# A change to a kernel

A Trainium2 kernel in raw Bass. Each change is traced through the code before it is run; then its result is given, and at the end why.

## The inputs

From the reference program:

~~~python
D_MODEL = 1024
BATCH = 1
SEQ = 256
DEPTH = 2
ROPE_THETA = 10000.0
EPS = 1e-6
LN_EPS = 1e-5
MLA_H = 8
MLA_NOPE = 64
MLA_ROPE = 32
MLA_V = 64
Q_LORA = 256
KV_LORA = 128
ATTN_BLOCK = 128
GDN_H = 4
GDN_DK = 128
GDN_DV = 128
CONV_W = 4
GDN_CHUNK = 64
ML_H = 4
ML_DK = 64
ML_DV = 128
ML_CHUNK = 64
SWA_H = 8
SWA_KV = 2
SWA_D = 64
WINDOW = 128
N_EXPERTS = 64
N_GROUPS = 8
TOPK_GROUPS = 4
TOP_K = 8
D_EXPERT = 256
D_SHARED = 256
ROUTED_SCALE = 2.5
DISPATCH_BLOCK = 128
DN_ALPHA = (2 * DEPTH) ** 0.25
DN_BETA = (8 * DEPTH) ** -0.25
EV_SIZES = (Q_LORA, KV_LORA + MLA_ROPE, GDN_H * GDN_DK, GDN_H * GDN_DK, GDN_H * GDN_DV, GDN_H, GDN_H, GDN_H * GDN_DV)
OD_SIZES = (ML_H * ML_DK, ML_H * ML_DK, ML_H * ML_DV, ML_H, ML_H, ML_H * ML_DV, SWA_H * SWA_D, SWA_KV * SWA_D, SWA_KV * SWA_D)
EV_IN = sum(EV_SIZES)
OD_IN = sum(OD_SIZES)
EV_MIX = MLA_H * MLA_V + GDN_H * GDN_DV
OD_MIX = ML_H * ML_DV + SWA_H * SWA_D
kernel_name = "hybrid_mla_gdn_mlstm_swa_moe_deepnorm"
~~~

The reference program's inputs, by name, type and shape:

~~~text
x: float32 [1, 256, 1024]
positions: int32 [1, 256]
ev_w_in: float32 [1, 1024, 2472]
mla_q_norm: float32 [1, 256]
mla_w_qb: float32 [1, 256, 768]
mla_kv_norm: float32 [1, 128]
mla_w_kvb: float32 [1, 128, 1024]
gdn_conv: float32 [1, 4, 1536]
gdn_a_log: float32 [1, 4]
gdn_dt_bias: float32 [1, 4]
gdn_norm: float32 [1, 128]
ev_w_out: float32 [1, 1024, 1024]
od_w_in: float32 [1, 1024, 2312]
mlstm_b_i: float32 [1, 4]
mlstm_b_f: float32 [1, 4]
mlstm_norm: float32 [1, 512]
swa_sinks: float32 [1, 8]
od_w_out: float32 [1, 1024, 1024]
ln1_g: float32 [2, 1024]
ln1_b: float32 [2, 1024]
router_w: float32 [2, 1024, 64]
router_b: float32 [2, 64]
moe_w_gate: float32 [2, 64, 1024, 256]
moe_w_up: float32 [2, 64, 1024, 256]
moe_w_down: float32 [2, 64, 256, 1024]
shared_w_gate: float32 [2, 1024, 256]
shared_w_up: float32 [2, 1024, 256]
shared_w_down: float32 [2, 256, 1024]
ln2_g: float32 [2, 1024]
ln2_b: float32 [2, 1024]
~~~

## The kernel

This version passes the check below. Parts that the changes do not touch are left out, as marked.

~~~python
from contextlib import ExitStack
import numpy as np
import concourse.bass as bass
from concourse import mybir
F32 = mybir.dt.float32
BF16 = mybir.dt.bfloat16
F32R = mybir.dt.float32r
I32 = mybir.dt.int32
ALU = mybir.AluOpType
ACT = mybir.ActivationFunctionType
AX = mybir.AxisListType
P = 128
D = 1024
S = 256
NT = S // P
KD = D // P
HALF = KD // 2
BANK = 512
N_EXP = 64
# ... lines 20 to 23 left out
FE = 256
KF = FE // P
CAPACITY = 32
# ... lines 27 to 30 left out
MAX_OVER = 64
# ... lines 32 to 36 left out
QUADS = N_EXP // 8
# ... lines 38 to 51 left out
QUARTER = P // 4
CONV_W = 4
LH, LK, LV = 4, 64, 128
# ... lines 55 to 65 left out
def semaphore_groups(made, prefixes):
    return [named(**{n[len(p) + 1:]: sem for n, sem in made.items() if n.startswith(p + "_")}) for p in prefixes]
# ... lines 68 to 73 left out
def zeroed(nc, made):
    numbers = sorted(sem.num for sem in made.values())
    first = numbers[0]
    for i, n in enumerate(numbers):
        if i + 1 == len(numbers) or numbers[i + 1] != n + 1:
            nc.gpsimd.sem_clear(range(first, n + 1))
            first = numbers[i + 1] if i + 1 < len(numbers) else 0
class Chain:
    def __init__(self, eng, sem):
        self.eng, self.sem, self.n = eng, sem, 0
    def __call__(self, instruction):
        self.n += 1
        instruction.then_inc(self.sem, 1)
        self.eng.wait_ge(self.sem, self.n)
def over(ap, axis, n):
    v = ap.unsqueeze(axis)
    shape = list(v.shape)
    shape[axis] = n
    return v.to_broadcast(shape)
def persistent(ctx, nc):
# ... lines 94 to 106 stand in the diff
    k.upto = sb("upto", [P, P])
    k.no_later = sb("no_later", [P, 2 * P])
    k.no_later_T = sb("no_later_T", [P, P])
    k.off_strict = sb("off_strict", [P, P])
    k.block8 = sb("block8", [P, P])
# ... lines 112 to 166 left out
def gain_centred(nc, k, w, t, centre, op):
    return nc.vector.scalar_tensor_tensor(w.resid[:, t, :], w.resid[:, t, :], centre, k.ln[:, 0, :], op, ALU.mult)
def scale_shifted(nc, k, w, t):
    return nc.vector.scalar_tensor_tensor(k.x[:, t, :], w.resid[:, t, :], w.rstd[:, t:t + 1], k.ln[:, 1, :], ALU.mult, ALU.add)
# ... lines 171 to 174 left out
EXPERT_SEMAPHORES = dict(
    experts="router gu0a gu0b gu1a gu1b dn0 dn1 dn_first dn_norm dn_tokens",
    moe="mixed variance1 root1 normed1 tables shared_w shared_wd xT_psum xT dve x_high parts logits scores selected places "
            "table_sb table_dram "
            "table_back shared_up shared_h shared_silu shared_hT_psum shared_hT "
            "match early_match early_gather early_xsel match_bf quad_gates slot_gates gates_read silu h up up_half gather_a gather_b xsel_a xsel_b turned turned_sb "
            "gates matchT half_combined match_turned high low down combined "
            "y_ready sums0 squared0 variance root resid1 centred1 act_ln normed stored eps")
def load_up_half(sp, k, d, layer, par, pair, half, sem):
    sp.dma_start(k.w_up[2 * par + half][:].rearrange("p a k f -> p (a k f)").unsqueeze(1),
                 d.moe_up[layer, bass.ds(pair, 1), :, half].rearrange("i p e n -> p i (e n)")).then_inc(sem, 16)
def load_up_single(sp, k, d, layer, place, pair, which, half, sem):
    own = slice(place * KD * FE, (place + 1) * KD * FE)
    sp.dma_start(k.w_up[2 + half][:].rearrange("p a k f -> p (a k f)")[:, own].unsqueeze(1).unsqueeze(1),
                 d.moe_up[layer, bass.ds(pair, 1), :, half, bass.ds(which, 1)].rearrange("i p e n -> p i e n")).then_inc(sem, 16)
def load_down_half(sp, place, d, layer, double, half, sem):
    sp.dma_start(place.rearrange("p e j n -> p (e j n)").unsqueeze(1),
                 d.moe_down[layer, bass.ds(double, 1), half].rearrange("i p e n -> p i (e n)")).then_inc(sem, 16)
def load_down_part(sp, place, d, layer, double, half, part, sem):
    sp.dma_start(place.rearrange("p e j n -> p (e j n)").unsqueeze(1),
                 d.moe_down[layer, bass.ds(double, 1), half, :, 2 * part:2 * part + 2].rearrange("i p e n -> p i (e n)")
                 ).then_inc(sem, 16)
def load_down_single(sp, place, d, layer, double, half, which, sem):
    sp.dma_start(place[:, :, half * BANK:(half + 1) * BANK],
                 d.moe_down[layer, bass.ds(double, 1), half, :, bass.ds(which, 1)].rearrange("i p e (j n) -> p (i e j) n", j=KF)
                 ).then_inc(sem, 16)
def down_ring(k, half):
    return k.w_down_both[:, 2 * half:2 * half + 2].rearrange("p e j n -> p (e j n)").rearrange("p (e j n) -> p e j n", e=4, j=KF)
def load_early_experts(sp, k, d, layer, x, places_0_1_free):
    sp.dma_start(k.router_w[:], d.router_w[layer].rearrange("(k p) e -> p k e", k=KD)).then_inc(x.router, 16)
    sp.dma_start(k.router_b[:], d.router_b[layer:layer + 1].to_broadcast([P, N_EXP])).then_inc(x.router, 16)
# ... lines 206 to 208 left out
    load_down_half(sp, down_ring(k, 0), d, layer, 1, 0, x.dn0)
def output_and_experts(nc, k, d, layer, x, s, border, chunks, mixer, out=None, fetch_next=None):
# ... lines 211 to 213 left out
    def sb(name, shape, dt=F32):
        nonlocal end
        place, size = end, int(np.prod(shape[1:])) * (2 if dt is BF16 else 4)
        end += -(-size // 32) * 32
        assert end <= SHARED_OFFSET
        return at(name, shape, dt, place)
    w1 = named(**layer_norm_tiles(lambda n, sh: sb(f"mix_{n}", sh), at("mix_resid", [P, NT, D], F32, RESID_OFFSET)))
    w = named(**layer_norm_tiles(sb, at("resid", [P, NT, D], F32, RESID_OFFSET)))
# ... lines 222 to 227 left out
    shared_w = mixer.shared_w if layer else at("shared_weights", [P, 2, KD, FE], F32, SHARED_OFFSET - 8 * KF * D)
    high = at("out_high", [P, D], F32R, SHARED_OFFSET)
    low = at("out_low", [P, D], F32R, SHARED_OFFSET + 4 * D)
    shared_wd = k.mixT[:].rearrange("p (j c) t -> p j (c t)", j=KF)
# ... lines 232 to 234 left out
    hT = at("hT", [P, 2, KF * P], F32, end)
# ... lines 236 to 249 left out
    place = sb("place", [P, NT, N_EXP])
    sh = sb("shared_h", [P, NT, FE])
    ssilu = sb("shared_silu", [P, NT, FE])
    shT = sb("shared_hT", [P, NT, KF, P])
    count = sb("expert_tokens", [MAX_OVER, NT, N_EXP])
# ... lines 255 to 259 left out
    table = sb("table", [MAX_OVER, 4])
    table_i = sb("table_i", [MAX_OVER, 4], I32)
    matchT = sb("matchT", [P, 4, P], F32R)
    assert end <= SHARED_OFFSET - 8 * KF * D
    back_i = at("back_i", [P, MAX_OVER, 4], I32, SHARED_OFFSET + 15 * D)
# ... lines 265 to 272 stand in the diff
    shared_bank = (1, 7)
    def looped(q):
        return not isinstance(q, int)
    def up_bank(i):
        return 6 - i % 2
# ... lines 278 to 286 left out
        half = k.w_up[2 * par + kk // HALF][:].rearrange("p a k f -> p (a k f)")
        return half.rearrange("p (e a k f) -> p e a k f", e=2, a=2, k=HALF)[:, e, :, kk % HALF, :]
    def pe_up(half, par, i, bank, landed, by_tiles=False):
        nc.tensor.wait_ge(gu[par][half], landed)
        for kk in range(half * HALF, (half + 1) * HALF):
            if by_tiles and kk % 2 == 0:
                nc.tensor.wait_ge((s.xsel_a, s.xsel_b)[kk // 2 % 2], 2 * (kk // 4) + 2)
            for e in range(2):
                own = (2 * i + e) * SLOTS
                last = nc.tensor.matmul(k.psum[e * SLOTS:(e + 1) * SLOTS, bank, :], xsel[:, kk, own:own + SLOTS],
                                        up_view(par, e, kk), start=kk == 0, stop=kk == KD - 1)
        return last
    def pe_gather(taken, matched, chunks):
        pe_wait = nc.tensor.wait_ge
        pe_wait(s.match, matched)
        for kk in chunks:
            if kk >= 3:
                pe_wait((s.xsel_a, s.xsel_b)[(kk - 3) % 2], taken + (kk - 3) // 2 + 1)
            for t in range(NT):
                cols = slice(t * 8 * CAPACITY, (t + 1) * 8 * CAPACITY)
                for part in (x_high, x_low):
                    last = nc.tensor.matmul(k.psum[:, gather_bank[kk], cols], part[:, t, kk, :],
                                            match[:, t].rearrange("p e s -> p (e s)"), start=part is x_high, stop=part is x_low)
# ... lines 310 to 314 left out
    def pe_first_gather(t, j):
        for c in range(2):
            cols = slice(c * 8 * CAPACITY, (c + 1) * 8 * CAPACITY)
            for part in (x_high, x_low):
                last = nc.tensor.matmul(k.psum[:, first_bank[j], cols], part[:, t, 2 * j + c, :],
                                        match[:, t].rearrange("p e s -> p (e s)"), start=part is x_high, stop=part is x_low)
        return last
    def pe_gather_two(bank):
        for c in range(4):
            for t in range(NT):
                cols = slice(c * P + t * 2 * CAPACITY, c * P + (t + 1) * 2 * CAPACITY)
                for part in (x_high, x_low):
                    last = nc.tensor.matmul(k.psum[:, bank, cols], part[:, t, 4 * (bank - 4) + c, :],
                                            match[:, t, 0:2, :].rearrange("p e s -> p (e s)"), start=part is x_high,
                                            stop=part is x_low)
        return last
    def two_filled(first):
        return [xsel[:, first:first + 4, 0:P].rearrange("p c (e t s) -> p c t e s", e=2, t=NT)[:, :, t] for t in range(NT)]
# ... lines 333 to 342 left out
    def pe_turn(bank):
        for j in range(KF):
            last = nc.tensor.transpose(k.psum[:, bank, j * P:(j + 1) * P], h[:, j * P:(j + 1) * P], k.ident[:])
        return last
    def pe_turn_match(bank):
        for double in range(2):
            for t in range(NT):
                n = 2 * double + t
                last = nc.tensor.matmul(k.psum[:, bank, n * P:(n + 1) * P],
                                        match_bf[:, t, 4 * double:4 * double + 4].rearrange("p e s -> p (e s)"),
                                        k.ident_bf[:], start=True, stop=True)
        return last
    def pe_unit(places, n):
        for j in range(KF):
            for e in range(4):
                own = j * P + e % 2 * SLOTS + n % 2 * CAPACITY
                last = nc.tensor.matmul(k.psum[e * CAPACITY:(e + 1) * CAPACITY, unit_bank[n], :],
                                        hT[:, e // 2, own:own + CAPACITY], places[e][:, j, :], start=j == 0, stop=j == KF - 1)
        return last
    def pe_combine(double, half, t, begin=False):
        for o in (high, low):
            last = nc.tensor.matmul(k.psum[:, 2 * t + half, :], matchT[:, 2 * double + t, :], o[:, t * BANK:(t + 1) * BANK],
                                    start=begin and o is high, stop=True, skip_group_check=True)
# ... lines 366 to 372 left out
    def pe_pass_down(places, half, bank):
        for j in range(KF):
            for e in range(2):
                last = nc.tensor.matmul(k.psum[e * SLOTS:(e + 1) * SLOTS, bank, :], hT[:, 0, j * P + e * SLOTS:j * P + (e + 1) * SLOTS],
                                        places[e][:, j, half * BANK:(half + 1) * BANK],
                                        start=j == 0, stop=j == KF - 1)
        return last
    def pe_pass_combine(step):
        for o in (high, low):
            for t in range(NT):
                for half in range(2):
                    e = half if step == 0 else 1 - half
                    rows = slice((e * NT + t) * CAPACITY, (e * NT + t + 1) * CAPACITY)
                    last = nc.tensor.matmul(k.psum[:, 2 * t + half, :], matchT[rows, 0, :], o[rows, half * BANK:(half + 1) * BANK],
# ... lines 387 to 390 left out
    dn = [x.dn0, x.dn1]
    def sync(sp):
        mixer.sync(sp)
        mixer.over(sp)
        if layer == 0:
            sp.dma_start(shared_w[:].rearrange("p a k f -> p (a k f)"), d.shared_up[layer]).then_inc(s.shared_w, 16)
        load_down_half(sp, first_down[:], d, layer, 0, 0, x.dn_first)
# ... lines 398 to 401 left out
        sp.wait_ge(s.normed1, NT)
        load_down_part(sp, norm_down, d, layer, 1, 1, 0, x.dn_norm)
        sp.wait_ge(s.xT_psum, 2 * NT)
        sp.wait_ge(s.parts, NT)
        load_down_part(sp, token_down, d, layer, 1, 1, 1, x.dn_tokens)
# ... lines 407 to 445 stand in the diff
            sp.wait_ge(s.combined, UNITS)
            with sp.Fori(0, (n_over + 1) // 2) as i:
                experts = [sp.value_load(k.over_dram[bass.ds(2 * i + j, 1), 0:1], min_val=0,
                                         max_val=N_EXP - 1) for j in range(2)]
                sp.wait_ge(s.combined, i + UNITS + 1)
                for j, e in enumerate(experts):
# ... lines 452 to 455 left out
        if fetch_next is not None:
            fetch_next(sp)
        if out is not None:
# ... lines 459 to 463 left out
    def tensor(pe):
# ... lines 465 to 467 left out
        for t in range(NT):
            mixer.mixed_tile(pe, t)
            for half in range(2):
                output_product(nc, k, t, half, chunks, begin=False).then_inc(s.mixed, 1)
# ... lines 472 to 485 left out
        def shared_up(t, rows):
            for kk in rows:
                last = nc.tensor.matmul(k.psum[:, shared_bank[t], :], k.xT[:, kk, t * P:(t + 1) * P], shared_w[:, :, kk, :],
                                        start=kk == 0, stop=kk == KD - 1)
            return last
        def places(t):
            pe.wait_ge(s.selected, t + 1)
            nc.tensor.matmul(k.psum[:, 3 * t, N_EXP:2 * N_EXP], k.before_bf[:], sel_bf[:, t, :], start=True, stop=True
                             ).then_inc(s.places, 1)
# ... lines 495 to 498 left out
        shared_up(0, range(0, 2))
        turn_x(1)
        logits(1)
        places(0)
        shared_up(0, range(2, 4))
# ... lines 504 to 507 left out
        places(1)
        nc.tensor.matmul(k.psum[0:MAX_OVER, 0, 2 * N_EXP:(2 + NT) * N_EXP], k.ones_bf[:, 0:MAX_OVER],
                         sel_bf[:].rearrange("p t e -> p (t e)"), start=True, stop=True).then_inc(s.places, 1)
        shared_up(0, range(4, 5))
# ... lines 512 to 516 left out
        def shared_down(t, half):
            for j in range(KF):
                nc.tensor.matmul(k.psum[:, 2 * t + half, :], shT[:, t, j, :], shared_wd[:, j, half * BANK:(half + 1) * BANK],
                                 start=False, stop=True, skip_group_check=True)
        def shared_turn():
            pe.wait_ge(s.shared_h, NT)
            for t in range(NT):
                for j in range(KF):
                    last = nc.tensor.transpose(k.psum[:, 7, (t * KF + j) * P:(t * KF + j + 1) * P], sh[:, t, j * P:(j + 1) * P],
                                               k.ident[:])
# ... lines 527 to 536 stand in the diff
        def next_gathered(q):
            pe.wait_ge(s.low, 8 * q + 4)
            pe.wait_ge(s.turned_sb, 4 * q + 3)
            pe_gather(4 * (q + 1), q + 2, range(KD))
            pe.wait_ge(s.quad_gates, q + 2)
            pe.wait_ge(s.match_bf, q + 2)
            pe.wait_ge(s.xsel_b, 4 * q + 7)
            pe_slot_gates().then_inc(s.slot_gates, 1)
        def combine(q, double, n, begin=False):
# ... lines 546 to 566 stand in the diff
            pe.wait_ge(s.quad_gates, 1)
            pe.wait_ge(s.match_bf, 1)
            pe_slot_gates().then_inc(s.slot_gates, 1)
            pe_turn_match(4).then_inc(s.match_turned, 1)
            up(0, 1, 0)
            turn(0, 0)
            up(0, 1, 1)
            pe.wait_ge(s.turned_sb, 1)
            up(0, 2, 0)
# ... lines 576 to 600 stand in the diff
            up(q, 1, 1)
            pe.wait_ge(s.turned_sb, 4 * q + 1)
            up(q, 2, 0)
            turn(q, 1)
# ... lines 605 to 611 stand in the diff
                with pe.If(q == SHARED_DOWN):
                    pe.wait_ge(s.shared_wd, 16)
                    pe.wait_ge(s.shared_hT, 1)
# ... lines 615 to 621 stand in the diff
            up(q, 3, 1)
# ... lines 623 to 636 stand in the diff
        first_quad()
        with pe.Fori(1, QUADS - 1) as q:
            quad(q)
        pe.wait_ge(s.table_dram, 16)
        n_over = pe.value_load(k.over_dram[0:1, 2:3], min_val=0, max_val=MAX_OVER)
        quad(QUADS - 1, final=True)
        for n in (2, 3):
            combine(QUADS - 1, 1, n)
        with pe.If(n_over > 0):
            nc.tensor.transpose(k.psum[:, 6, 0:P], k.ident[:], k.ident[:]).then_inc(s.combined, 1)
            with pe.Fori(0, (n_over + 1) // 2) as i:
                pe.wait_ge(s.match_bf, 2 * i + QUADS + 2)
# ... lines 649 to 651 left out
                pe.wait_ge(s.xsel_a, i + 4 * QUADS + 1)
                pe.wait_ge(s.xsel_b, i + 4 * QUADS + 1)
                pe.wait_ge(gu[1][0], 128 * i + 16 * (PAIRS // 2) + 128)
                pe_up(0, 1, 0, 6, 16 * (PAIRS // 2)).then_inc(s.up_half, 1)
                pe_up(1, 1, 0, 6, 16 * (PAIRS // 2)).then_inc(s.up, 1)
# ... lines 657 to 661 left out
                pe_pass_down(k.w_down[2:4], 1, 7).then_inc(s.down, 1)
# ... lines 663 to 665 left out
                pe_pass_combine(1).then_inc(s.combined, 1)
            nc.tensor.transpose(k.psum[:, 6, 0:P], k.ident[:], k.ident[:]).then_inc(s.y_ready, 1)
    def scalar(act):
# ... lines 669 to 696 left out
        def shared_silu(t):
            act.wait_ge(s.shared_up, t + 1)
            nc.scalar.activation(ssilu[:, t, :], k.psum[:, shared_bank[t], 0:FE], ACT.Silu).then_inc(s.shared_silu, 1)
        def take_selected(taken):
            for c in range(KD // 2):
                act.wait_ge(s.gather_a, taken + c + 1)
                nc.scalar.copy(filled(2 * c), gathered(2 * c)).then_inc(s.xsel_a, 1)
# ... lines 704 to 706 left out
        for j in (0, 2):
            act.wait_ge(s.gather_a, j + 2)
            nc.scalar.copy(first_filled(j, 1), first_gathered(j)).then_inc(s.xsel_a, 2)
        def take_silu(p, i):
            act.wait_ge(s.up, p + 1)
            nc.scalar.activation(silu[:], up_ps(i)[:, 0:FE], ACT.Silu).then_inc(s.silu, 1)
        def take_turned(p, i):
            act.wait_ge(s.turned, p + 1)
            nc.scalar.copy(hT[:, i % 2, :], up_ps(i)[:, 0:FE]).then_inc(s.turned_sb, 1)
# ... lines 716 to 757 stand in the diff
        act.wait_ge(s.table_dram, 16)
        n_over = act.value_load(k.over_dram[0:1, 2:3], min_val=0, max_val=MAX_OVER)
        with act.If(n_over > 0):
            act.dma_start(back_i[:].rearrange("p b c -> p (b c)"),
                          k.over_dram.rearrange("b c -> (b c)").unsqueeze(0).to_broadcast([P, MAX_OVER * 4])
                          ).then_inc(s.table_back, 16)
            with act.Fori(0, (n_over + 1) // 2) as i:
                act.wait_ge(s.gather_a, i + 4 * QUADS + 1)
                for to, of in zip(two_filled(0), two_gathered(4)):
                    last = nc.scalar.copy(to, of)
                last.then_inc(s.xsel_a, 1)
                act.wait_ge(s.up, i + PAIRS + 1)
# ... lines 770 to 772 left out
                nc.scalar.copy(matchT[:, 0, :], k.psum[:, 5, 0:P]).then_inc(s.turned_sb, 1)
                act.wait_ge(s.down, i + UNITS + 1)
# ... lines 775 to 783 left out
        nc.scalar.activation(w.root[:, 0:1], w.squares0[:], ACT.Sqrt, scale=1.0 / D, bias=w.ln_eps[:, 0:1]).then_inc(s.root, 1)
        if out is not None:
# ... lines 786 to 788 left out
            nc.scalar.activation(w.off_mean[:], w.total[:], ACT.Copy, scale=-1.0 / D).then_inc(s.centred1, 1)
# ... lines 790 to 793 left out
            nc.scalar.activation(w.root[:, 1:2], w.squares[:], ACT.Sqrt, scale=1.0 / D, bias=w.ln_eps[:, 0:1]).then_inc(s.root, 1)
# ... lines 795 to 799 left out
    def gpsimd(pool):
# ... lines 801 to 805 left out
        with pool.Fori(1, QUADS) as q:
            pool.wait_ge(s.slot_gates, q)
            gates_of(q)
        pool.wait_ge(s.quad_gates, QUADS)
        for quarter in range(1, P // QUARTER):
            pool.wait_ge(s.tables, 31 + quarter)
            nc.gpsimd.tensor_copy(k.ln[quarter * QUARTER:(quarter + 1) * QUARTER], k.ln[0:QUARTER]).then_inc(s.tables, 1)
        pool.wait_ge(s.tables, 31 + P // QUARTER)
# ... lines 814 to 816 left out
    def vector(dve):
# ... lines 818 to 847 left out
        def shared_h(t):
            dve.wait_ge(s.shared_silu, t + 1)
            nc.vector.tensor_tensor(sh[:, t, :], ssilu[:, t, :], k.psum[:, shared_bank[t], FE:2 * FE],
                                    ALU.mult).then_inc(s.shared_h, 1)
# ... lines 852 to 864 left out
        def place_of(t):
            dve.wait_ge(s.places, t + 1)
            step(nc.vector.scalar_tensor_tensor(place[:, t, :], k.psum[:, 3 * t, N_EXP:2 * N_EXP], 1.0, sel[:, t, :],
                                                ALU.add, ALU.mult))
        def first_match(t, done):
            nc.vector.tensor_tensor(match[:, t], over(k.slot_no[:], 1, 8), over(place[:, t, 0:8], 2, CAPACITY),
# ... lines 871 to 881 left out
        def match_matrix(q):
            slot = over(over(k.slot_no[:], 1, 8), 1, NT)
            places = over(place[:, :, 0:8] if q is None else place[:, :, bass.ds(8 * q, 8)], 3, CAPACITY)
            if q is not None:
                nc.vector.tensor_tensor(match[:], slot, places, ALU.is_equal).then_inc(s.match, 1)
            nc.vector.tensor_tensor(match_bf[:], slot, places, ALU.is_equal).then_inc(s.match_bf, 1)
        def take_selected(taken, c):
            dve.wait_ge(s.gather_b, taken + c + 1)
            nc.vector.tensor_copy(filled(2 * c + 1), gathered(2 * c + 1)).then_inc(s.xsel_b, 1)
        def read_slot_gates():
            nc.vector.tensor_reduce(slot_gate[:], k.psum[:, 7, 0:12].rearrange("p (j c) -> p j c", j=4), AX.X,
                                    ALU.add).then_inc(s.gates_read, 1)
        def first_selected(j):
            dve.wait_ge(s.gather_b, j + 1)
            nc.vector.tensor_copy(first_filled(j, 1), first_gathered(j)).then_inc(s.xsel_b, 2)
# ... lines 897 to 911 left out
        def overflow_table():
            dve.wait_ge(s.places, NT + 1)
            step(nc.vector.tensor_copy(flat(count[:]), k.psum[0:MAX_OVER, 0, 2 * N_EXP:(2 + NT) * N_EXP]))
            step(nc.vector.tensor_scalar(over1[:], count[:], CAPACITY + 0.5, None, ALU.is_gt))
            for n in range(2, P // CAPACITY):
                step(nc.vector.tensor_scalar(over2[:], count[:], n * CAPACITY + 0.5, None, ALU.is_gt))
# ... lines 918 to 930 left out
            step(nc.vector.tensor_scalar(table[:, 0:1], table[:, 0:1], N_EXP - 1.0, None, ALU.min))
            nc.vector.tensor_copy(table_i[:], table[:]).then_inc(s.table_sb, 1)
        def gated_h(q, i):
            dve.wait_ge(s.silu, 4 * q + i + 1)
            if i == 0:
# ... lines 936 to 945 stand in the diff
            gated_h(q, 3)
            if not final:
                for c in range(KD // 2):
                    take_selected(4 * (q + 1), c)
# ... lines 950 to 970 stand in the diff
                with dve.If(q == SHARED_UP):
                    dve.wait_ge(s.shared_hT_psum, 1)
                    nc.vector.tensor_copy(shT[:].rearrange("p t j c -> p (t j c)"), k.psum[:, 7, :]).then_inc(s.shared_hT, 1)
        gated_h(0, 0)
# ... lines 975 to 989 stand in the diff
        quad(QUADS - 1, final=True)
        dve.wait_ge(s.table_dram, 16)
        n_over = dve.value_load(k.over_dram[0:1, 2:3], min_val=0, max_val=MAX_OVER)
        with dve.If(n_over > 0):
            dve.wait_ge(s.table_back, 16)
            nc.vector.tensor_copy(back[:], back_i[:]).then_inc(s.gates, 1)
            dve.wait_ge(s.gates, 2)
            dve.wait_ge(s.combined, UNITS + 1)
            slot = over(k.slot_no[:], 1, NT)
            with dve.Fori(0, (n_over + 1) // 2) as i:
                experts = [dve.value_load(k.over_dram[bass.ds(2 * i + j, 1), 0:1], min_val=0,
                                          max_val=N_EXP - 1) for j in range(2)]
                dve.wait_ge(s.combined, i + UNITS + 1)
                for j, e in enumerate(experts):
                    nc.vector.tensor_scalar(shifted[:, :, j], place[:, :, bass.ds(e, 1)].rearrange("p t o -> p (t o)"),
                                            back[:, bass.ds(2 * i + j, 1), 1], None, ALU.subtract
                                            ).then_inc(s.match, 1)
                    dve.wait_ge(s.match, 4 * i + 2 * j + QUADS + 1)
# ... lines 1008 to 1010 left out
                    dve.wait_ge(s.match, 4 * i + 2 * j + QUADS + 2)
                    nc.vector.tensor_copy(quad_gates[:, :, j, :], gate_parts[:, :, bass.ds(e, 1), :].rearrange("p t o c -> p t (o c)")
                                          ).then_inc(s.match_bf, 1)
                dve.wait_ge(s.gather_a, i + 4 * QUADS + 1)
                nc.vector.tensor_reduce(slot_gate[:, 0:1], k.psum[:, 7, 0:3], AX.X, ALU.add).then_inc(s.gates_read, 1)
                for to, of in zip(two_filled(4), two_gathered(5)):
                    last = nc.vector.tensor_copy(to, of)
                last.then_inc(s.xsel_b, 1)
                dve.wait_ge(s.silu, i + PAIRS + 1)
                dve.wait_ge(s.gates_read, i + QUADS + 1)
# ... lines 1021 to 1026 left out
        dve.wait_ge(s.tables, 32 + P // QUARTER - 1)
        for half in range(2):
            cols = slice(half * BANK, (half + 1) * BANK)
            dve.wait_ge(s.combined, UNITS - 3 + 2 * half)
            step(nc.vector.scalar_tensor_tensor(w.resid[:, 0, cols], k.x[:, 0, cols], ALPHA, k.psum[:, half, :], ALU.mult, ALU.add,
                                                accum_out=w.sums0[:, half:half + 1]))
        nc.vector.tensor_scalar(w.off_mean0[:], w.sums0[:, 0:1], w.sums0[:, 1:2], -1.0 / D, ALU.add, ALU.mult).then_inc(s.sums0, 1)
        dve.wait_ge(s.sums0, 1)
        def residual1():
            for half in range(2):
                dve.wait_ge(s.combined, UNITS - 2 + 2 * half)
                residual(nc, k, w, 1, half).then_inc(s.resid1, 1)
        if out is not None:
            residual1()
        centred0 = xsel[:, 2:4, :].rearrange("p a b -> p (a b)")
        step(nc.vector.scalar_tensor_tensor(centred0, w.resid[:, 0, :], w.off_mean0[:, 0:1], k.ln[:, 0, :], ALU.add, ALU.mult))
        dve.wait_ge(s.root, 1)
        step(nc.vector.reciprocal(w.rstd[:, 0:1], w.root[:, 0:1]))
        nc.vector.scalar_tensor_tensor(k.x[:, 0, :], centred0, w.rstd[:, 0:1], k.ln[:, 1, :], ALU.mult, ALU.add).then_inc(s.normed, 1)
        if out is None:
            for half in range(2):
                dve.wait_ge(s.combined, UNITS - 2 + 2 * half)
# ... lines 1049 to 1058 left out
        if out is None:
            scale_shifted(nc, k, w, 1).then_inc(s.normed, 1)
        else:
            for half in range(2):
                part = slice(half * BANK, (half + 1) * BANK)
                nc.vector.scalar_tensor_tensor(k.x[:, 1, part], w.resid[:, 1, part], w.rstd[:, 1:2], k.ln[:, 1, part], ALU.mult,
# ... lines 1065 to 1089 left out
def channel_chunk(nc, k, c, place):
    w = columns_of(k, 1 + c // GH)
    for kk in range(KD):
        last = nc.tensor.matmul(place, w[:, kk, (c % GH) * P:(c % GH + 1) * P], k.xT[:, kk, :],
# ... lines 1094 to 1105 left out
def even_first_loads(sp, k, d, first):
    xT, w0 = k.xT[:].rearrange("p k t -> p (k t)"), latent_columns(k)
    for quarter, here in enumerate((first.in_0, first.in_1, first.in_2, first.in_3)):
# ... lines 1109 to 1113 left out
def attention_tensor(nc, pe, s, k, a, meanwhile=None):
    for t in range(NT):
# ... lines 1116 to 1127 left out
        if meanwhile is not None:
            meanwhile(t)
        for half in range(2):
# ... lines 1131 to 1138 left out
        for half in range(2):
# ... lines 1140 to 1148 left out
def attention_scalar(nc, act, s, k, a, meanwhile=None):
    for t in range(NT):
# ... lines 1151 to 1155 left out
        if a.sinks is not None:
            act.wait_ge(s.sunk, t + 1)
            nc.scalar.activation(a.sunk[:], a.sunk[:], ACT.Exp).then_inc(s.sink_exp, 1)
        if meanwhile is not None:
            meanwhile(t)
        for half in range(2):
# ... lines 1162 to 1166 left out
def attention_vector(nc, dve, step, s, k, a, meanwhile=None):
    for t in range(NT):
        keys = (t + 1) * P
        for b in range(4):
# ... lines 1171 to 1173 left out
            first, other = a.in_bank[b]
            nc.vector.tensor_tensor(a.pr[:, first:other + 1:other - first, 0:keys],
# ... lines 1176 to 1185 left out
        for half in range(2):
# ... lines 1187 to 1197 left out
        for half in range(2):
# ... lines 1199 to 1231 left out
def even_mixer(nc, k, d, e, first, x, border, s, m, g):
# ... lines 1233 to 1326 left out
    def sync(sp):
# ... lines 1328 to 1330 left out
        sp.dma_start(e.a_log[:], d.gdn_a_log.to_broadcast([P, GH])).then_inc(k.s_gdn_w, 16)
        sp.dma_start(e.dt_bias[:], d.gdn_dt_bias.to_broadcast([P, GH])).then_inc(k.s_gdn_w, 16)
        for i, sem in enumerate((s.w1, s.w2, k.s_gv_w)):
            sp.dma_start(slot(1 + i), d.ev_columns[i]).then_inc(sem, 16)
# ... lines 1335 to 1338 left out
        sp.dma_start(k.x[:], d.x.rearrange("b (t p) n -> p (b t) n", p=P)).then_inc(first.x, 16)
        sp.dma_start(e.o_gain[:], d.gdn_norm.to_broadcast([P, GD])).then_inc(k.s_gain, 16)
        for i, src in enumerate((d.ln1_g, d.ln1_b)):
            sp.dma_start(k.ln[:, i, :], src[0:1].to_broadcast([P, D])).then_inc(k.s_out_w, 16)
        for half, (used, n) in enumerate(((s.g_psum, QK_CHUNKS), (s.g_psum, G_CHUNKS))):
            sp.wait_ge(used, n)
# ... lines 1345 to 1348 left out
    def tensor(pe):
# ... lines 1350 to 1359 left out
        pe.wait_ge(first.in_3, 32)
# ... lines 1361 to 1455 left out
        def pair(t, i):
            tok = slice(t * P, (t + 1) * P)
            half = [slice(t * P + c * HALF_T, t * P + (c + 1) * HALF_T) for c in range(2)]
            lhs, rhs = ((kT, kbT), (kbT, kT), (kT, qT))[i]
            for h in range(H):
                if i == 2:
                    last = nc.tensor.matmul(k.psum[:, 4 * t + 3, h * P:(h + 1) * P], lhs[:, h, tok], rhs[:, h, tok],
                                            start=True, stop=True)
                    continue
                for c in range(2):
                    last = nc.tensor.matmul(k.psum[rows[c], 4 * t + 2 * i, h * HALF_T:(h + 1) * HALF_T], lhs[:, h, half[c]],
                                            rhs[:, h, half[c]], start=True, stop=True)
                if i == 1:
                    last = nc.tensor.matmul(k.psum[rows[1], 4 * t + 2, HC + h * HALF_T:HC + (h + 1) * HALF_T],
                                            lhs[:, h, half[1]], rhs[:, h, half[0]], start=True, stop=True)
            last.then_inc(g.pair_psum, 1)
# ... lines 1472 to 1580 left out
        output_product(nc, k, 0, 0, ATTENTION, begin=True)
# ... lines 1582 to 1590 left out
        output_product(nc, k, 0, 1, ATTENTION, begin=True)
# ... lines 1592 to 1597 left out
        output_product(nc, k, 1, 0, ATTENTION, begin=True)
# ... lines 1599 to 1613 left out
    def scalar(act):
# ... lines 1615 to 1703 left out
        def take_turned(i, t):
            act.wait_ge(g.T_psum, 3 * t + i + 1)
            nc.scalar.copy((qT, kT, kbT)[i][:, :, t * P:(t + 1) * P], heads(bank((6, 4, 2)[i] + t))).then_inc(g.T_a, 1)
# ... lines 1707 to 1788 left out
    def vector(dve, step):
# ... lines 1790 to 1952 left out
        dve.wait_ge(first.x, 16)
# ... lines 1954 to 1961 left out
    def sb(name, shape, dt=F32):
        return ctx.enter_context(nc.sbuf_tensor(f"ev_{name}", shape, dt))
# ... lines 1964 to 1987 left out
def odd_mixer(nc, k, d, x, moe, border, p, w, m):
# ... lines 1989 to 2042 left out
    def first_loads(sp):
        sp.wait_ge(border.cleared, 1)
        for i, src in enumerate((d.mlstm_b_i, d.mlstm_b_f)):
            sp.dma_start(k.gate_bias[:, i:i + 1], src.rearrange("o h -> h o")).then_inc(p.bias, 16)
        sp.wait_ge(moe.up, PAIRS - 1)
        sp.dma_start(columns_of(k, 1), win[:, :, OD_SQ:OD_SK]).then_inc(p.sq_w, 16)
        sp.dma_start(columns_of(k, 0), win[:, :, 0:OD_V]).then_inc(p.qk_w, 16)
        sp.wait_ge(moe.down, UNITS - 2)
        sp.dma_start(kv_w[:, :, 0:KV], win[:, :, OD_SK:OD_END]).then_inc(p.kv_w, 16)
        sp.dma_start(kv_w[:, :, KV:KVG], win[:, :, OD_GATES:OD_O]).then_inc(p.kv_w, 16)
    def sync(sp):
        sp.wait_ge(moe.up, PAIRS)
# ... lines 2055 to 2057 left out
        sp.dma_start(m_gain[:], d.mlstm_norm.to_broadcast([P, C])).then_inc(p.small, 16)
        sp.dma_start(sinks[:], d.swa_sinks.to_broadcast([P, WH])).then_inc(p.small, 16)
        for i, src in enumerate((d.ln1_g, d.ln1_b)):
            sp.dma_start(k.ln[:, i, :], src[1:2].to_broadcast([P, D])).then_inc(p.out_w, 16)
# ... lines 2062 to 2064 left out
        for half, used in enumerate((w.v_psum, w.o_psum)):
            sp.wait_ge(used, NT)
# ... lines 2067 to 2069 left out
        sp.dma_start(shared_w[:].rearrange("p a k f -> p (a k f)"), d.shared_up[1]).then_inc(moe.shared_w, 16)
    def tensor(pe):
# ... lines 2072 to 2117 left out
        pe.wait_ge(p.gates_read, 1)
# ... lines 2119 to 2151 left out
        output_product(nc, k, 0, 0, WINDOWED, begin=True)
        pe.wait_ge(m.pairs, H)
        for t in range(NT):
            for h in range(H):
                place = k.psum[:, 4 + 2 * t + h // 2, (h % 2) * (LV + 1):(h % 2 + 1) * (LV + 1)]
                for kt in range(t + 1):
                    first = S if kt else t * P
                    last = nc.tensor.matmul(place, weights[:, h, first:first + P], v1[:, kt, h, :], start=kt == 0, stop=kt == t)
            last.then_inc(m.out_psum, 1)
        output_product(nc, k, 0, 1, WINDOWED, begin=True)
        output_product(nc, k, 1, 0, WINDOWED, begin=True)
# ... lines 2163 to 2245 left out
    def vector(dve, step):
        dve.wait_ge(border.cleared, 1)
        step(nc.vector.memset(off[:], 0.0))
        half, own = WD // 2, slice(MLA_R // 2, None)
# ... lines 2250 to 2263 left out
        nc.vector.engine_nop().then_inc(p.gates_read, 1)
# ... lines 2265 to 2270 left out
        def meanwhile(t):
# ... lines 2272 to 2279 left out
            else:
# ... lines 2281 to 2284 left out
                for h in range(H):
                    for u in range(NT):
                        place = slice(S, S + P) if u else slice(0, P)
# ... lines 2288 to 2318 left out
def decoder_trunk(nc, d):
    with ExitStack() as ctx:
# ... lines 2321 to 2325 left out
        *even, first = semaphore_groups(made_mixer, EVEN_SEMAPHORES)
# ... lines 2327 to 2401 left out
~~~

## The check

Each version is built for the chip and then run in the instruction-level simulator with its race detector on. The run must end, and the outputs must be finite and agree with the reference within bounds. A version can fail by a data race, a semaphore race, a deadlock, NaN or inf, wrong values, a read of memory that it has not written, or a refusal by the build. The simulator fills memory that was never written with NaN and refuses most reads of bytes that still belong to an earlier tile.

## Change 1, to the kernel above

~~~diff
--- before.py
+++ after.py
@@ -94,13 +94,13 @@
     def sb(name, shape, dt=F32):
         return ctx.enter_context(nc.sbuf_tensor(name, shape, dt))
     k = named()
-    k.x = sb("x_tokens", [P, NT, D])
+    k.norm_tokens = sb("norm_and_tokens", [P, 2, NT, D])
+    k.ln, k.x = k.norm_tokens[:, 0], k.norm_tokens[:, 1]
     k.xT = sb("x_transposed", [P, KD, S])
     k.w_up_both = sb("w_up_ring", [P, 4, 2, KD, FE])
     k.w_up = [k.w_up_both[:, i] for i in range(4)]
     k.w_down_both = sb("w_down_ring", [P, 4, KF, D])
     k.w_down = [k.w_down_both[:, i] for i in range(4)]
-    k.ln = sb("ln_gain_bias", [P, 2, D])
     k.mixT = sb("mixed_transposed", [P, KD, S])
     k.cos = sb("rope_cos", [P, NT, MLA_R // 2 + WD // 2])
     k.sin = sb("rope_sin", [P, NT, MLA_R // 2 + WD // 2])
@@ -265,8 +265,10 @@
     back = at("back", [P, MAX_OVER, 4], F32, SHARED_OFFSET + 13 * D)
     shifted = at("shifted", [P, NT, 2], F32, SHARED_OFFSET + 14 * D)
     first_down = at("first_down", [P, 4, KF, BANK], F32, SHARED_OFFSET)
-    norm_down, token_down = [ap.rearrange("p a n -> p (a n)").rearrange("p (e j n) -> p e j n", e=2, j=KF) for ap in (k.ln[:], k.x[:])]
+    third_down = k.norm_tokens[:].rearrange("p i a n -> p (i a n)").rearrange("p (e j n) -> p e j n", e=4, j=KF)
+    norm_down, token_down = third_down[:, 0:2], third_down[:, 2:4]
     ring_down = [[down_ring(k, half)[:, e] for e in range(4)] for half in range(2)]
+    third_ring_down = [[third_down[:, e] for e in range(4)], ring_down[1]]
     last_ps = k.psum[:, 7, :]
     gather_bank = (6, 4, 7, 6, 4, 7, 6, 4)
     first_bank = (6, 4, 5, 7)
@@ -407,39 +409,48 @@
         def refill_up(p, i, half):
             sp.wait_ge((s.up_half, s.up)[half], p - 1)
             load_up_half(sp, k, d, layer, i % 2, p, half, gu[i % 2][half])
-        def refill_down(double, half, used):
+        def refill_down(double, half, used, place=None, sem=None):
             sp.wait_ge(s.down, used)
-            load_down_half(sp, down_ring(k, half), d, layer, double, half, dn[half])
+            load_down_half(sp, down_ring(k, half) if place is None else place, d, layer, double, half, dn[half] if sem is None else sem)
         for p in (2, 3):
             for half in range(2):
                 refill_up(p, p, half)
-        refill_up(4, 4, 0)
+        for half in range(2):
+            refill_up(4, 4, half)
         refill_down(2, 1, 4)
-        refill_up(4, 4, 1)
-        refill_up(5, 5, 0)
-        refill_up(5, 5, 1)
+        for half in range(2):
+            refill_up(5, 5, half)
         refill_up(6, 6, 0)
         refill_down(2, 0, 6)
-        sp.wait_ge(s.down, 8)
-        for i, src in enumerate((d.ln2_g, d.ln2_b)):
-            sp.dma_start(k.ln[0:QUARTER, i, :], src[layer:layer + 1].to_broadcast([QUARTER, D])).then_inc(s.tables, 16)
-        def refills(q, final=False):
-            refill_up(4 * q + 2, 2, 1)
+        refill_up(6, 6, 1)
+        refill_down(3, 0, 8, third_down, x.dn_norm)
+        def refills(q):
             for half in range(2):
                 refill_up(4 * q + 3, 3, half)
-            if not final:
-                refill_up(4 * q + 4, 0, 0)
-            for half in range(2):
-                refill_down(2 * q + 1, half, 8 * q + 2 + 2 * half)
-        with sp.Fori(1, QUADS - 1) as q:
-            refills(q)
+            refill_up(4 * q + 4, 0, 0)
+            refill_down(2 * q + 2, 0, 8 * q + 2)
             refill_up(4 * q + 4, 0, 1)
+            refill_down(2 * q + 1, 1, 8 * q + 4)
             for half in range(2):
                 refill_up(4 * q + 5, 1, half)
             refill_up(4 * q + 6, 2, 0)
-            for half in range(2):
-                refill_down(2 * q + 2, half, 8 * q + 6 + 2 * half)
-        refills(QUADS - 1, final=True)
+        with sp.Fori(1, QUADS - 2) as q:
+            refills(q)
+            refill_down(2 * q + 3, 0, 8 * q + 6, third_down, x.dn_norm)
+            refill_up(4 * q + 6, 2, 1)
+            refill_down(2 * q + 2, 1, 8 * q + 8)
+        q = QUADS - 2
+        refills(q)
+        sp.wait_ge(s.down, 8 * q + 6)
+        for i, src in enumerate((d.ln2_g, d.ln2_b)):
+            sp.dma_start(k.ln[0:QUARTER, i, :], src[layer:layer + 1].to_broadcast([QUARTER, D])).then_inc(s.tables, 16)
+        refill_up(4 * q + 6, 2, 1)
+        refill_down(2 * q + 2, 1, 8 * q + 8)
+        q = QUADS - 1
+        for half in range(2):
+            refill_up(4 * q + 3, 3, half)
+        for half in range(2):
+            refill_down(2 * q + 1, half, 8 * q + 2 + 2 * half)
         sp.wait_ge(s.table_dram, 16)
         n_over = sp.value_load(k.over_dram[0:1, 2:3], min_val=0, max_val=MAX_OVER)
         with sp.If(n_over > 0):
@@ -527,10 +538,11 @@
             last.then_inc(s.shared_hT_psum, 1)
         def up(q, i, half):
             pe_up(half, i % 2, i, up_bank(i), 16 * (2 * q + i // 2 + 1)).then_inc((s.up_half, s.up)[half], 1)
-        def next_up(q):
-            pe.wait_ge(s.xsel_a, 4 * q + 8)
-            pe.wait_ge(s.xsel_b, 4 * q + 8)
-            pe_up(0, 0, 0, 6, 16 * (2 * q + 3)).then_inc(s.up_half, 1)
+        def next_up(q, half):
+            if half == 0:
+                pe.wait_ge(s.xsel_a, 4 * q + 8)
+                pe.wait_ge(s.xsel_b, 4 * q + 8)
+            pe_up(half, 0, 0, 6, 16 * (2 * q + 3)).then_inc((s.up_half, s.up)[half], 1)
         def turn(q, i):
             pe.wait_ge(s.h, 4 * q + i + 1)
             pe_turn(up_bank(i)).then_inc(s.turned, 1)
@@ -546,21 +558,22 @@
             half, t = n // 2, n % 2
             pe.wait_ge(s.low, 8 * q + 4 * double + n + 1)
             pe_combine(double, half, t, begin=begin).then_inc(s.combined, 1)
-        def down(q, double, places, landed, begin=False, final=False):
+        def first_two(q, double, places, landed):
             pe.wait_ge(s.turned_sb, 4 * q + 2 * double + 2)
-            for n in range(4):
-                if n % 2 == 0:
-                    for sem, count in landed[n // 2]:
-                        pe.wait_ge(sem, count)
-                if n == 1:
-                    pe.wait_ge(s.matchT, q + 1)
-                if final and n == 2:
-                    combine(q, double, 0)
-                    combine(q, double, 1)
-                pe_unit(places[n // 2], n).then_inc(s.down, 1)
-                if n == 2 and not final:
-                    combine(q, double, 0, begin=begin)
-                    combine(q, double, 1, begin=begin)
+            for sem, count in landed[0]:
+                pe.wait_ge(sem, count)
+            pe_unit(places[0], 0).then_inc(s.down, 1)
+            pe.wait_ge(s.matchT, q + 1)
+            pe_unit(places[0], 1).then_inc(s.down, 1)
+        def third(places, landed):
+            for sem, count in landed[1]:
+                pe.wait_ge(sem, count)
+            pe_unit(places[1], 2).then_inc(s.down, 1)
+        def last_two(q, double, places, landed, begin=False):
+            third(places, landed)
+            for n in range(2):
+                combine(q, double, n, begin=begin)
+            pe_unit(places[1], 3).then_inc(s.down, 1)
         def first_quad():
             pe_up(0, 0, 0, 6, 16, by_tiles=True).then_inc(s.up_half, 1)
             pe_up(1, 0, 0, 6, 16, by_tiles=True).then_inc(s.up, 1)
@@ -576,25 +589,28 @@
             turn(0, 1)
             shared_up(0, range(5, 6))
             pe.wait_ge(s.matchT, 1)
-            down(0, 0, [[first_down[:, e] for e in range(4)], ring_down[1]], [[(x.dn_first, 16)], [(x.dn1, 16)]], begin=True)
+            places, landed = [[first_down[:, e] for e in range(4)], ring_down[1]], [[(x.dn_first, 16)], [(x.dn1, 16)]]
+            first_two(0, 0, places, landed)
             up(0, 2, 1)
+            last_two(0, 0, places, landed, begin=True)
             pe.wait_ge(s.low, 3)
             up(0, 3, 0)
             turn(0, 2)
-            shared_up(0, range(6, KD)).then_inc(s.shared_up, 1)
             up(0, 3, 1)
             next_gathered(0)
             turn(0, 3)
-            next_up(0)
+            next_up(0, 0)
+            shared_up(0, range(6, KD)).then_inc(s.shared_up, 1)
+            pe.wait_ge(s.gates_read, 2)
+            places, landed = [ring_down[0], third_ring_down[0]], [[(x.dn0, 16)], [(x.dn_norm, 16), (x.dn_tokens, 16)]]
+            first_two(0, 1, places, landed)
             pe.wait_ge(s.shared_h, 1)
-            combine(0, 0, 2, begin=True)
-            combine(0, 0, 3, begin=True)
-            pe.wait_ge(s.gates_read, 2)
-            down(0, 1, [ring_down[0], [place[:, e] for place in (norm_down, token_down) for e in range(2)]],
-                 [[(x.dn0, 16)], [(x.dn_norm, 16), (x.dn_tokens, 16)]])
+            for n in (2, 3):
+                combine(0, 0, n, begin=True)
+            next_up(0, 1)
+            last_two(0, 1, places, landed)
         def quad(q, final=False):
-            landed = lambda double: [[(dn[half], 16 * (2 * q + double))] for half in range(2)]
-            up(q, 0, 1)
+            landed = [[(dn[0], 16 * (q + 1))], [(dn[1], 32 * q)]]
             pe.wait_ge(s.low, 8 * q - 1)
             up(q, 1, 0)
             turn(q, 0)
@@ -605,7 +621,9 @@
             pe_turn_match(7).then_inc(s.match_turned, 1)
             for n in (2, 3):
                 combine(q - 1, 1, n)
-            down(q, 0, ring_down, landed(0))
+            first_two(q, 0, ring_down, landed)
+            up(q, 2, 1)
+            last_two(q, 0, ring_down, landed)
             if looped(q):
                 with pe.If(q == SHARED_UP):
                     shared_up(1, range(KD)).then_inc(s.shared_up, 1)
@@ -615,7 +633,6 @@
                     for t in range(NT):
                         for half in range(2):
                             shared_down(t, half)
-            up(q, 2, 1)
             pe.wait_ge(s.low, 8 * q + 3)
             up(q, 3, 0)
             turn(q, 2)
@@ -623,14 +640,23 @@
             if not final:
                 next_gathered(q)
                 turn(q, 3)
-                next_up(q)
             for n in (2, 3):
                 combine(q, 0, n)
             if final:
                 turn(q, 3)
+                landed = [[(dn[0], 16 * (q + 2))], [(dn[1], 16 * (2 * q + 1))]]
+                first_two(q, 1, ring_down, landed)
+                for n in range(2):
+                    combine(q, 1, n)
+                third(ring_down, landed)
+                pe_unit(ring_down[1], 3).then_inc(s.down, 1)
             else:
+                next_up(q, 0)
                 pe.wait_ge(s.gates_read, q + 2)
-            down(q, 1, ring_down, landed(1), final=final)
+                landed = [[(x.dn_norm, 16 * (q + 1))], [(dn[1], 16 * (2 * q + 1))]]
+                first_two(q, 1, third_ring_down, landed)
+                next_up(q, 1)
+                last_two(q, 1, third_ring_down, landed)
             if looped(q):
                 with pe.If(q == SHARED_UP):
                     shared_turn()
@@ -716,42 +742,47 @@
         def take_match(q, bank):
             act.wait_ge(s.match_turned, q + 1)
             nc.scalar.copy(matchT[:].rearrange("p i n -> p (i n)"), k.psum[:, bank, :]).then_inc(s.matchT, 1)
-        def take_high(q, double, first=False):
+        def take_high(q, double, up_next=None):
             for n in range(4):
                 t, unit = n % 2, 8 * q + 4 * double
-                act.wait_ge(s.down, 2 if first and n == 0 else unit + n + 1)
+                if n == 2 and up_next is not None:
+                    take_silu(*up_next)
+                act.wait_ge(s.down, unit + n + 1)
                 if n >= 2:
                     act.wait_ge(s.combined, unit + n - 1)
+                elif not looped(q) and q == 0 and double:
+                    act.wait_ge(s.combined, n + 3)
                 nc.scalar.copy(high[:, t * BANK:(t + 1) * BANK], k.psum[:, unit_bank[n], :]).then_inc(s.high, 1)
-        def pair(q, i, final=False):
-            p = 4 * q + i
-            take_silu(p, i)
-            if i == 3 and not final:
+        def last_pair(q, final=False):
+            take_silu(4 * q + 3, 3)
+            if not final:
                 take_selected(4 * (q + 1))
-            take_turned(p, i)
+            take_turned(4 * q + 3, 3)
+            if not looped(q) and q == 0:
+                shared_silu(0)
+            take_high(q, 1, None if final else (4 * q + 4, 0))
         def quad(q, final=False):
-            pair(q, 0)
-            pair(q, 1)
+            take_turned(4 * q, 0)
+            take_silu(4 * q + 1, 1)
+            take_turned(4 * q + 1, 1)
             act.wait_ge(s.combined, 8 * q)
             take_match(q, 7)
-            take_high(q, 0)
+            take_high(q, 0, (4 * q + 2, 2))
             if looped(q):
                 with act.If(q == SHARED_UP):
                     shared_silu(1)
-            pair(q, 2)
-            pair(q, 3, final=final)
-            take_high(q, 1)
+            take_turned(4 * q + 2, 2)
+            last_pair(q, final=final)
         take_silu(0, 0)
         take_match(0, 4)
         take_turned(0, 0)
-        pair(0, 1)
+        take_silu(1, 1)
+        take_turned(1, 1)
         act.wait_ge(s.table_sb, 1)
         act.dma_start(k.over_dram, table_i[:]).then_inc(s.table_dram, 16)
-        take_high(0, 0, first=True)
-        pair(0, 2)
-        shared_silu(0)
-        pair(0, 3)
-        take_high(0, 1)
+        take_high(0, 0, (2, 2))
+        take_turned(2, 2)
+        last_pair(0)
         with act.Fori(1, QUADS - 1) as q:
             quad(q)
         quad(QUADS - 1, final=True)
@@ -936,10 +967,12 @@
                 dve.wait_ge(s.gates_read, q + 1)
             nc.vector.scalar_tensor_tensor(h[:], silu[:], slot_gate[:, i:i + 1], up_ps(i)[:, FE:2 * FE], ALU.mult,
                                            ALU.mult).then_inc(s.h, 1)
-        def take_low(q, double):
+        def take_low(q, double, h_next=None):
             for n in range(4):
                 t = n % 2
                 own = slice(t * BANK, (t + 1) * BANK)
+                if n == 2 and h_next is not None:
+                    gated_h(*h_next)
                 dve.wait_ge(s.high, 8 * q + 4 * double + n + 1)
                 nc.vector.tensor_tensor(low[:, own], k.psum[:, unit_bank[n], :], high[:, own], ALU.subtract).then_inc(s.low, 1)
         def last_pair(q, final=False):
@@ -950,21 +983,21 @@
                 dve.wait_ge(s.slot_gates, q + 2)
                 dve.wait_ge(s.h, 4 * q + 4)
                 read_slot_gates()
-            take_low(q, 1)
+            if not looped(q) and q == 0:
+                shared_h(0)
+            take_low(q, 1, None if final else (q + 1, 0))
         def next_match(q):
             dve.wait_ge(s.match_turned, q + 1)
             match_matrix(q + 1)
         def quad(q, final=False):
-            gated_h(q, 0)
             dve.wait_ge(s.turned, 4 * q + 1)
             gated_h(q, 1)
-            take_low(q, 0)
+            take_low(q, 0, (q, 2))
             if looped(q):
                 with dve.If(q == SHARED_UP):
                     shared_h(1)
             if not final:
                 next_match(q)
-            gated_h(q, 2)
             dve.wait_ge(s.turned, 4 * q + 3)
             last_pair(q, final=final)
             if looped(q):
@@ -975,15 +1008,13 @@
         overflow_table()
         dve.wait_ge(s.turned, 1)
         gated_h(0, 1)
-        take_low(0, 0)
+        take_low(0, 0, (0, 2))
         next_match(0)
-        gated_h(0, 2)
-        shared_h(0)
         dve.wait_ge(s.turned, 3)
         last_pair(0)
         with dve.Fori(1, QUADS - 1) as q:
             quad(q)
-        dve.wait_ge(s.down, 8)
+        dve.wait_ge(s.down, 8 * (QUADS - 2) + 6)
         for t in range(NT):
             step(nc.vector.tensor_tensor(k.x[:, t, :], x_high[:, t].rearrange("p k c -> p (k c)"),
                                          x_low[:, t].rearrange("p k c -> p (k c)"), ALU.add))
~~~

### Trace

1. The diff, in order.
   - `persistent`: `k.norm_tokens` [P,2,NT,D] replaces `k.x` and `k.ln`, which become views. Total bytes are unchanged.
   - Views: `third_down` spans all of it; `norm_down` and `token_down` are its parts; `third_ring_down` is new.
   - `sync`: refills reordered. Half 0 of the odd doubles 3 to 13 now goes to `third_down` on `x.dn_norm`; the `ln2` loads move later.
   - `tensor`: `next_up` takes a half; `down` splits into `first_two`, `third`, `last_two`; the first quad is reordered.
   - `scalar`: the next silu moves inside `take_high`; a `combined` wait is added for quad 0.
   - `vector`: the next `gated_h` moves inside `take_low`; `shared_h(0)` moves; the wait before rebuilding `k.x` becomes `8 * (QUADS - 2) + 6`.

2. Shapes. `third_down` flattens 2·2·1024 = 4096 elements into e=4, j=2, n=512. Elements 0..2047 are `k.ln` (e=0,1) and 2048..4095 are `k.x` (e=2,3), so `norm_down` and `token_down` cover the same bytes as before. `load_down_half` flattens a contiguous view. Legal.

3. Do the weight counts match the loads?
   - `dn0`: early double 1 gives 16, `refill_down(2, 0, 6)` gives 32, then doubles 4..12 in the loop, 14 at q=6, 15 at q=7. `16 * (q + 1)` is 32 for double 2 and 128 for double 14. The final `16 * (q + 2)` = 144 is the ninth load.
   - `dn1`: double 2 is the second load (the passing q=1 count of 32 fixes the initial one), and double 3 the third. `32 * q` and `16 * (2 * q + 1)` give 32 and 48 at q=1, 224 and 240 at q=7.
   - `dn_norm`: part 0 gives 16, double 3 gives 32, loop loads 5..13. At q=6, `16 * (q + 1)` = 112, the seventh load.

   Counts agree.

4. Does a refill overwrite weights still read, or share a count?
   - Double 3 into `third_down` waits `s.down` 8; quad 0 reads it in units 2 and 3 of double 1, ending at 8.
   - The loop load waits 8q+6, the end of `first_two(q, 1, third_ring_down, ...)`.
   - Ring half 0 is rewritten after 8q+2, half 1 after 8q+4 and 8q+8, each after its two readers.

   Each refill follows the tensor wait for the preceding load, so increments of two loads do not mix in a wait. The Trainium skill's DMA page says only the full 16 means landed; every threshold is a full multiple.

5. Can the sync queue and TensorE block each other? At q=1, sync waits `up` 6, `up_half` 7, `down` 10, `up` 7, `down` 12, `up` 8, `up_half` 9, `down` 14, `up` 9, `down` 16. PE emits `up(1,1,1)`, `up(1,2,0)`, `first_two` (down 10), `up(1,2,1)`, `last_two` (12), pair 3, `next_up` half 0, `first_two` (14), `next_up` half 1, `last_two` (16). The same order. In quad 0: up 3, down 4, up 4, up_half 5, down 6, up 5, down 8; also PE order. At q=7 only pair 31 and double 15 remain, after 58 and 60. No cycle.

6. Does the overflow pass depend on the shrunken `dn0` total? Its visible wait is `gu[1][0]` at `128 * i + 16 * (PAIRS // 2) + 128`: eight single loads per trip, four up and four down, so the down loads count there. The loading lines are left out; that arithmetic accounts for them all.

7. When are `k.ln` and `k.x` reclaimed? Double 13 is the last user of `third_down`, at q=6; its units 0 and 1 end at 8·6+6 = 54. Sync waits 54 before the `ln2` DMAs, and vector waits 54 before writing `k.x`. Pool waits `tables` 32 before copying quarters, so it follows the DMAs. Ordered.

8. Do `high` and `low` survive quad 0's late combines? `first_two(0, 1, ...)` now precedes `combine(0, 0, 2)`, so `s.down` 5 alone would let ScalarE overwrite `high` slot 0. The added `act.wait_ge(s.combined, n + 3)` requires 3 for n=0 and 4 for n=1, exactly those combines. `low` follows `s.high`. Other quads issue combines 2 and 3 before the next unit 0.

9. Can that wait hang? PE needs `shared_h` 1 before those combines. ACT runs `shared_silu(0)` before `take_high(0, 1)`, and DVE runs `shared_h(0)` before `take_low(0, 1)`. PE finished `shared_up(0, 6..7)` earlier, after `next_up(0, 0)`. Bank 1 is therefore read by `shared_h` before `combine(0, 0, 2, begin=True)` starts there. No cycle.

10. Single buffers `silu` and `h`. `take_silu(2, 2)` inside `take_high(0, 0)` follows `take_turned(1, 1)`, which implies `h` 2, so `silu` of pair 1 was read. `gated_h(q, 2)` follows `high` 8q+2, which follows `first_two` and its `turned_sb` 4q+2, so pair 1's `h` was transposed. Likewise `gated_h(q + 1, 0)` follows `turned_sb` 4q+4, and `read_slot_gates` precedes it on VectorE. `hT` half 0 is rewritten only after `turn(q, 2)` or `turn(q + 1, 0)`, both later on PE than the preceding `last_two`.

11. Does the interleaving deadlock? ACT at n=2 needs `up` 4q+5; PE issues `next_up(q, 1)` right after `first_two(q, 1)`, needing only `s.down` predecessors. DVE writes low 0 and 1 before waiting on that silu, so PE's combines 0 and 1 proceed. At q=6 `up_next` is (28, 0) and `h_next` (7, 0), so final `quad(7)` rightly starts with `take_turned(28, 0)`.

12. PSUM. `unit_bank` is left out, but `low` 8q+3 guards `up(q, 3, 0)` on bank 5, fitting unit 2 there; the gather's `low` 8q+4 guard fits banks 4 and 7 for the others. Unit 2 comes after `turned_sb` 4q+2 or 4q+4, which frees bank 5. `up(q, 2, 1)` and `next_up` use bank 6, already freed by `turned_sb` 4q+1, or by 4q+3 and the `xsel` waits. `gates_read` precedes unit 1 on bank 7; `low` 4 and `xsel` 8 precede unit 0 of quad 0's double 1. The up halves and the units and combines between them sit in different banks, so the zero region in the Trainium skill's PSUM page does not join them.

13. Weighing. Counts, buffer reuse and queue orders all close. The riskiest new access is `take_high(0, 1)` overwriting `high` ahead of the delayed combines, closed by `act.wait_ge(s.combined, n + 3)`; next is reclaiming `k.norm_tokens`, closed at `s.down` 54. Remaining doubt lies in the left-out lines. The forecast is a pass.

Verdict before the run: it passes the check (chance of passing: 86 in 100).

### Result

The version read memory that it had not written, or went out of bounds.

~~~text
RuntimeError: Attempt to read data for sbuf tensor moe0_first_down_243 (id: 230) accessed memory that's potentially conflicting with
  - moe0_out_high_207 (line 213, 
~~~

## Trying a fix

The message, cut after "line 213,", reports a read of `moe0_first_down_243` (id 230) meeting `moe0_out_high_207`; line 213 belongs to the latter. Both start at `SHARED_OFFSET`. `first_down` takes 16 * D bytes, 4 * D per expert; `high` covers expert 0, `low` expert 1. Quad 0's `first_two` reads all four experts in unit 0 and again in unit 1, bringing `s.down` to 1, then 2. The old `take_high(0, 0, first=True)` waited for 2 at n=0. The change dropped `first`, so ScalarE waits for 1 and may write `high` while unit 1 still reads its weights. A repair must restore that count of 2 for quad 0, double 0, n=0 only. Placed in `take_high`, it also protects `low`, written only after `s.high` 1.

~~~diff
--- before.py
+++ after.py
@@ -748,5 +748,6 @@
                 if n == 2 and up_next is not None:
                     take_silu(*up_next)
-                act.wait_ge(s.down, unit + n + 1)
+                first = not looped(q) and q == 0 and not double and n == 0
+                act.wait_ge(s.down, 2 if first else unit + n + 1)
                 if n >= 2:
                     act.wait_ge(s.combined, unit + n - 1)
~~~

The first write of `high` now follows both units that read `first_down`, and the first write of `low` follows `s.high` 1. Unit 1 needs `s.matchT` 1, which ScalarE gives in `take_match(0, 4)` before this wait, and needs neither `high` nor `low`, so no cycle forms. No count or space total changes. The remaining risk is a second fault hidden behind this early stop, likely in the reordered PSUM or ring traffic, whose recounted thresholds agree. Chance of passing: 88 in 100.

The patched version passed the check.

The pass confirms that the ScalarE wait for both units cures the fault; no chip run was made. It adds no order beyond the need, since unit 1 reads the bytes that the first copy writes. The first copy's overlap with unit 1 is given up, as before the change. "A repair must restore that count" is too strong: an earlier ScalarE wait for `s.down` 2 would also order it, if it stands after `take_turned(1, 1)`, because `first_two` waits for `s.turned_sb` 2. The printed code shows no second place to mend.

## Why change 1 failed

The deciding rule is the simulator's: it refuses most reads, this one included, of bytes that another tile's write has taken over. Before the change, the threshold `2 if first and n == 0` kept the copy behind the last reader. The Trainium skill's architecture page says that engines run in parallel unless semaphores order them, so a chip could multiply by overwritten weights, depending on timing (not run).

The trace in hindsight. Step 8 stopped short; its sentences hold as far as they go. It asked "Do `high` and `low` survive quad 0's late combines?" and checked only who reads the old `high`, not what else its bytes hold when quad 0 starts. Step 4 asked whether "a refill" overwrites weights still read, so a ScalarE copy overwriting weights was never tested. Step 1 listed the added `combined` wait but not the removed argument `first=True`.

The printed code showed it: two `at(...)` lines with the same `SHARED_OFFSET`, and a removed special case that applied only to quad 0, the only quad that uses `first_down`. Asking why that case had its own threshold would have led to the overlap.

Step 13's claim that "buffer reuse" closes is therefore false, and its riskiest access was the wrong one: the unsafe copy is in `take_high(0, 0)`, not `take_high(0, 1)`. Step 11's "right after `first_two(q, 1)`" does not hold in quad 0, where the `shared_h` wait and two combines stand between, and `next_up(q, 1)` also waits for its weights; neither caused this failure.

To carry over. When a change drops a special-case wait threshold, find what it guarded, aliased buffers included: compare the offset and size of the tile written after the wait with those of the other tiles, and see that a wait still orders the write after every earlier access to those bytes.
